# A change to a kernel

A Trainium2 kernel in raw Bass for eight cores. Each change is traced through the code before it is run; then its result is given, and at the end why.

## The inputs

From the reference program:

~~~python
D_MODEL = 1024
BATCH = 8
SEQ = 2048
DEPTH = 1
DEC_BATCH = 128
DEC_SEQ = 8
PAST_LEN = 16384
PAGE_SIZE = 128
D_MIX = D_MODEL
D_REC = D_MIX // 2
D_CONV = D_MIX - D_REC
H_REC = 4
DK = D_REC // H_REC
DV = D_REC // H_REC
CONV_W = 3
D_FF = 4 * D_MODEL
CHUNK = 64
N_MOD = 6
N_IN = 4 * D_REC + 3 * D_CONV
SPLITS = (D_REC, 2 * D_REC, 3 * D_REC, 4 * D_REC,
          4 * D_REC + D_CONV, 4 * D_REC + 2 * D_CONV)
EPS = 1e-6
kernel_name = "hymba_hgrn2_shortconv_adaln_step"
def setup_inputs(seed: int = 0) -> dict:
    key = jax.random.key(seed)
    ks = jax.random.split(key, 16)
    f32 = jnp.float32
    nrm = lambda k, shp, s: jax.random.normal(k, shp, f32) * s
    return {
        "x_prompt": nrm(ks[0], (BATCH, SEQ, D_MODEL), 1.0),
        "x_sample": nrm(ks[1], (DEC_BATCH, DEC_SEQ, D_MODEL), 1.0),
        "state_rec": nrm(ks[2], (DEPTH, DEC_BATCH, H_REC, DK, DV), 1.0),
        "state_conv": nrm(ks[3], (DEPTH, DEC_BATCH, CONV_W - 1, D_CONV), 1.0),
        "c_prompt": nrm(ks[4], (BATCH, D_MODEL), 1.0),
        "c_sample": nrm(ks[5], (DEC_BATCH, D_MODEL), 1.0),
        "lower_bounds": nrm(ks[6], (DEPTH + 1, D_REC), 0.1),
        "w_ada": nrm(ks[7], (DEPTH, D_MODEL, N_MOD * D_MODEL), 0.5 * D_MODEL ** -0.5),
        "b_ada": nrm(ks[8], (DEPTH, N_MOD * D_MODEL), 0.02),
        "w_in": nrm(ks[9], (DEPTH, D_MODEL, N_IN), D_MODEL ** -0.5),
        "w_conv": nrm(ks[10], (DEPTH, CONV_W, D_CONV), CONV_W ** -0.5),
        "g_onorm": 1.0 + nrm(ks[11], (DEPTH, D_REC), 0.02),
        "w_out": nrm(ks[12], (DEPTH, D_MIX, D_MODEL), D_MIX ** -0.5),
        "w_up": nrm(ks[13], (DEPTH, D_MODEL, D_FF), D_MODEL ** -0.5),
        "w_down": nrm(ks[14], (DEPTH, D_FF, D_MODEL), D_FF ** -0.5),
        "g_final": 1.0 + nrm(ks[15], (D_MODEL,), 0.02),
    }
~~~

## The kernel

This version passes the check below. Parts that the changes do not touch are left out, as marked.

~~~python
import math
from contextlib import ExitStack
import numpy as np
import concourse.bass as bass
import concourse.mybir as mybir
from concourse.ap import AP
from concourse.bass_utils import run_bass_kernel_spmd
F32 = mybir.dt.float32
BF16 = mybir.dt.bfloat16
ALU = mybir.AluOpType
AF = mybir.ActivationFunctionType
EPS = 1e-6
NCORES = 8
MSKP, MSKS, R8, IDF, NCF = 0, 128, 256, 272, 400
ENGS = ["pe", "act", "dve", "pool", "sp"]
class Buf:
    __slots__ = ("name", "w", "r", "lo", "hi", "al")
    def __init__(self, name, lo=None, hi=None):
        self.name = name
        self.w = None
        self.r = []
        self.lo = lo
        self.hi = hi
        self.al = None
class Chan:
    __slots__ = ("sem", "count", "name", "last")
    def __init__(self, name):
        self.name = name
        self.sem = None
        self.count = 0
        self.last = None
# ... lines 32 to 38 left out
    def phys(self):
        return (self.item or self.items[0]).t
    def __getitem__(self, k):
        return Lz(self, (("i", k),))
class Lz:
    __slots__ = ("v", "chain")
    def __init__(self, v, chain):
        self.v = v
        self.chain = chain
    def __getitem__(self, k):
        return Lz(self.v, self.chain + (("i", k),))
    def rearrange(self, pat, **kw):
        return Lz(self.v, self.chain + (("r", pat, kw),))
    def bitcast(self, dt):
        return Lz(self.v, self.chain + (("b", dt),))
    def ap(self):
        x = self.v.phys()
        for c in self.chain:
            if c[0] == "i":
                x = x[c[1]]
            elif c[0] == "r":
                x = x.rearrange(c[1], **c[2])
            else:
                x = x.bitcast(c[1])
        return x
def _r(x):
    return x.ap() if isinstance(x, Lz) else x
class Prog:
    def __init__(self, nc):
        self.nc = nc
        self.all = []
        self.ops = {e: [] for e in ENGS}
        self.chans = []
        self.bufs = {}
        self.auto = {}
        self.bias = 0
        self.pools = {}
        self.nv = 0
        self.lines = {}
        self.hist = {}
    def region(self, name, lo, hi):
        assert name not in self.bufs, name
        self.bufs[name] = Buf(name, lo, hi)
    def pool(self, name, tensors):
        self.pools[name] = []
        for k, (t, lo, hi) in enumerate(tensors):
            it = Item()
            it.pool, it.k, it.t, it.lo, it.hi = name, k, t, lo, hi
            it.busy, it.free_at, it.last, it.blocks = False, 0.0, [], set()
            self.pools[name].append(it)
    def take(self, name, sub=None, line=None):
        v = Virt()
# ... lines 91 to 101 left out
    def b(self, name):
        x = self.bufs.get(name)
        if x is None:
            x = self.bufs[name] = Buf(name)
        return x
    def aliases(self, x):
        if x.al is None:
            x.al = []
            if x.lo is not None:
                x.al = [y for y in self.bufs.values() if y is not x and y.lo is not None and y.lo < x.hi and x.lo < y.hi]
        return x.al
    def chan(self, name):
        c = Chan(name)
        self.chans.append(c)
        return c
    def chan_of(self, key):
        c = self.auto.get(key)
        if c is None:
            c = self.auto[key] = self.chan("a%d" % len(self.auto))
        return c
    def op(self, eng, fn, r=(), w=(), chan=None, prio=0, begun=()):
# ... lines 123 to 125 left out
        for lst in (r, w):
            nn = []
            for x in lst:
                if isinstance(x, Virt):
                    if x not in o.virt:
                        o.virt.append(x)
                        x.ops.append(o)
                    x = x.name
                nn.append(x)
            names.append(nn)
        o.rn, o.wn = names
        rd = [self.b(x) for x in o.rn]
# ... lines 138 to 159 left out
        def add(d):
            if d is not None:
                pre[d] = True
# ... lines 163 to 180 left out
        for bb in rd:
            if bb not in wt:
                bb.r.append(o)
        for bb in rd + wt:
            if bb.lo is not None:
                self.hist.setdefault(bb.name, []).append(o)
        for d in begun:
            pre.setdefault(d, False)
        o.deps = pre
        self.all.append(o)
        return o
    def arrange(self):
        LAT = {"pe": 0.27, "act": 0.17, "dve": 0.15, "pool": 0.17, "sp": 0.05}
        ALONE = {"pool": 0.33, "sp": 0.25, "act": 0.25}
        BOTH = {"pool": 0.195, "sp": 0.09, "act": 0.09}
# ... lines 196 to 199 left out
        for o in self.all:
            for d, full in o.deps.items():
                d.kids.append((o, full))
            for v in o.virt:
                v.left += 1
        guard = {}
        for its in self.pools.values():
            for it in its:
                if it.lo is not None:
# ... lines 209 to 213 left out
                    for o in it.blocks:
                        guard.setdefault(o, []).append(it)
        free = {e: 0.0 for e in ENGS}
        queue = {"sp": [], "pool": [], "act": []}
        pend = {e: [] for e in ENGS}
        for o in self.all:
            if o.left == 0:
                pend[o.eng].append(o)
        todo = len(self.all)
        t = 0.0
# ... lines 224 to 226 left out
        def item_for(v):
            best = None
            for it in v.items:
                if not it.busy and not it.blocks and it.free_at <= t + 1e-9 and (best is None or it.free_at < best.free_at):
                    best = it
            return best
        def can(o):
            return all(v.item is not None or ((v.prev is None or v.prev.item is not None) and item_for(v) is not None) for v in o.virt)
        def let(o, full):
            for k, f in o.kids:
                if f == full:
                    lat = (LAT[o.eng] if k.eng != o.eng else (0.0 if o.eng == "pe" else 0.08)) if full else 0.0
                    k.ready = max(k.ready, t + lat)
                    k.left -= 1
                    if k.left == 0:
                        pend[k.eng].append(k)
        def done(o):
            let(o, True)
            for v in o.virt:
                v.left -= 1
                if v.left == 0:
                    v.item.busy = False
                    v.item.free_at = t + 0.2
                    v.item.last = list(v.ops)
            for it in guard.get(o, ()):
                it.blocks.discard(o)
                it.free_at = t + 0.2
        while todo or ends or landing or any(queue.values()):
            for e in ENGS:
# ... lines 256 to 275 left out
                free[e] = t + o.cost
                self.ops[e].append(o)
                todo -= 1
                let(o, False)
                if o.chan is not None:
                    queue[e].append([t + o.cost + 1.0, o.nbytes / 1e6, o])
                else:
                    ends.append((t + o.cost, o))
            nxt = []
            nxt += [x[0] for x in ends] + [x[0] for x in landing]
            for e in ENGS:
                if pend[e]:
                    nxt.append(max(free[e], min(o.ready for o in pend[e])))
                    if free[e] > t:
                        nxt.append(free[e])
                    nxt += [o.ready for o in pend[e] if o.ready > t]
            for its in self.pools.values():
# ... lines 293 to 314 left out
            for q in queue.values():
                if q and q[0][0] <= t and q[0][1] <= 1e-9:
                    x = q.pop(0)
                    landing.append((t + 1.2, x[2]))
                    if q:
                        q[0][0] = max(q[0][0], t)
# ... lines 321 to 327 left out
    def final_wait(self, eng="sp"):
        self.last_wait = [(c, c.count * 16) for c in self.chans if c.count > 0]
    def emit(self):
        nc = self.nc
        place = {}
# ... lines 333 to 336 left out
        for e in ENGS:
            for o in self.ops[e]:
                last = {}
                kept = []
                for d in [d for d, full in o.deps.items() if full] + o.held:
                    if d.chan is not None:
                        kept.append(d)
                    elif d.eng != e or e != "pe":
                        if d.eng not in last or place[last[d.eng]] < place[d]:
                            last[d.eng] = d
                for d in last.values():
                    d.signal = True
                    kept.append(d)
                waits[o] = kept
        with ExitStack() as es:
            esem = {}
            for e in ["pe", "act", "dve", "pool"]:
                esem[e] = es.enter_context(nc.semaphore("sem_" + e))
            for c in self.chans:
                c.sem = es.enter_context(nc.semaphore("ch_" + c.name))
# ... lines 357 to 367 left out
                def wait(need):
                    for k, (sem, val) in need.items():
                        if waited.get(k, 0) < val:
                            h.wait_ge(sem, val)
                            waited[k] = val
# ... lines 373 to 387 left out
            def _(t):
                run("pe", t)
            @block.scalar
            def _(t):
                run("act", t)
            @block.vector
            def _(t):
                run("dve", t)
            @block.gpsimd
            def _(t):
                run("pool", t)
            @block.sync
            def _(t):
                run("sp", t)
def _c(fn, cost, nbytes=0):
    fn.cost = cost
    fn.nbytes = nbytes
    return fn
def _n(ap):
    return _r(ap).free_size()
def f_mm(specs):
    specs = list(specs)
    cost = sum(max((_n(r_) + 6) / 2400.0, 0.056) * (4 if _r(r_).dtype == F32 else 1) for (_, _, r_, _, _) in specs)
    def fn(e):
        ins = None
        for (o_, l_, r_, st, sp_) in specs:
            ins = e.matmul(_r(o_), lhsT=_r(l_), rhs=_r(r_), start=st, stop=sp_, skip_group_check=True)
        return ins
    return _c(fn, cost)
def f_tr(specs):
    specs = list(specs)
    def fn(e):
        ins = None
        for (o_, i_, id_) in specs:
            ins = e.transpose(out=_r(o_), in_=_r(i_), identity=id_)
        return ins
    return _c(fn, 0.06 * len(specs))
def f_act(out, in_, func, scale=None, bias=None, accum=None):
    kw = {}
    cost = 0.17 + _n(in_) * 0.000833
    if scale is not None:
        kw["scale"] = scale
        if not isinstance(scale, float):
            cost += 0.10
    if bias is not None:
        kw["bias"] = bias
        if not isinstance(bias, float):
            cost += 0.10
    if accum is not None:
        kw["accum_out"] = accum
        cost += 0.19
    return _c(lambda e: e.activation(out=_r(out), in_=_r(in_), func=func, **kw), cost)
def f_tt(out, in0, in1, op, pool=False):
    n = _n(out)
    return _c(lambda e: e.tensor_tensor(out=_r(out), in0=_r(in0), in1=_r(in1), op=op), 0.06 + n * 0.00237 if pool else 0.16 + n * 0.00104)
def f_ts(out, in0, s1, s2, op0, op1=None):
    cost = 0.24 + _n(out) * 0.0006
    if op1 is None:
        return _c(lambda e: e.tensor_scalar(out=_r(out), in0=_r(in0), scalar1=s1, scalar2=None, op0=op0), cost)
    return _c(lambda e: e.tensor_scalar(out=_r(out), in0=_r(in0), scalar1=s1, scalar2=s2, op0=op0, op1=op1), cost)
def f_stt(out, in0, scalar, in1, op0, op1):
    return _c(lambda e: e.scalar_tensor_tensor(out=_r(out), in0=_r(in0), scalar=scalar, in1=_r(in1), op0=op0, op1=op1), 0.22 + _n(out) * 0.00104)
def f_scan(out, d0, d1):
    return _c(lambda e: e.tensor_tensor_scan(out=out, data0=d0, data1=d1, initial=0.0, op0=ALU.mult, op1=ALU.add), 0.16 + _n(out) * 0.00208)
def f_copy(out, in_):
    return _c(lambda e: e.tensor_copy(out=_r(out), in_=_r(in_)), 0.12 + _n(out) * 0.0006)
def f_acopy(out, in_):
    return _c(lambda e: e.activation(out=_r(out), in_=_r(in_), func=AF.Copy), 0.17 + _n(in_) * 0.000833)
def f_dma(out, in_, issue=0.1, nbytes=None):
    if nbytes is None:
        nbytes = _r(out).size() * 4
    return _c(lambda e: e.dma_start(out=_r(out), in_=_r(in_)), issue, nbytes)
def f_memset(ap, val):
    return _c(lambda e: e.memset(ap, val), 0.1 + _n(ap) * 0.0006)
def build_program(report=None):
    nc = bass.Bass("TRN2", target_bir_lowering=False)
    def din(name, shape):
        return nc.dram_tensor(name, shape, F32, kind="ExternalInput").ap()
    def dout(name, shape):
        return nc.dram_tensor(name, shape, F32, kind="ExternalOutput").ap()
    xp_d = din("xp", [2048, 1024]); xs_d = din("xs", [128, 1024])
    srec_d = din("srec", [16, 4, 128, 128]); sconv_d = din("sconv", [16, 2, 512])
    cc_d = din("cc", [17, 1024]); lbnd_d = din("lbnd", [2, 512])
    wada_d = din("w_ada", [1024, 6144]); bada_d = din("b_ada", [6144])
    win_d = din("w_in", [1024, 3584]); wconv_d = din("w_conv", [3, 512]); gon_d = din("g_onorm", [512])
    wout_d = din("w_out", [1024, 1024]); wup_d = din("w_up", [1024, 4096]); wdn_d = din("w_down", [4096, 1024])
    gfin_d = din("g_final", [1024]); cF_d = din("constF", [128, NCF]); cB_d = din("constB", [128, 256])
    yp_d = dout("yp", [2048, 1024]); ys_d = dout("ys", [128, 1024]); recp_d = dout("recp", [4, 128, 128])
    convp_d = dout("convp", [2, 512]); recs_d = dout("recs", [16, 4, 128, 128]); convs_d = dout("convs", [16, 2, 512])
    x1_d = nc.dram_tensor("x1", [2176, 1024], F32, kind="Internal").ap()
    gate_d = nc.dram_tensor("gates", [2, 17, 1024], F32, kind="Internal").ap()
    P = Prog(nc)
    A = P.op
    es = ExitStack()
    es.enter_context(nc.allow_non_contiguous_dma(reason="small one-time strided vector loads / state rows"))
    cur = [(nc.sbuf_base + 63) // 32 * 32]
    top = nc.sbuf_usable_end
    def place(name, shape, dt=F32, parts=None, region=True):
        nb_ = (4 if dt == F32 else 2) * int(np.prod(shape[1:]))
        lo = cur[0]
        t = nc.alloc_sbuf_tensor_at(name, shape, dt, offset=lo)
        cur[0] = (lo + nb_ + 31) // 32 * 32
        assert lo + nb_ <= top, (name, lo + nb_ - top)
        if not region:
            pass
        elif parts is None:
            P.region(name, lo, lo + nb_)
        else:
            for i in range(parts):
                P.region(f"{name}_{i}", lo + nb_ * i // parts, lo + nb_ * (i + 1) // parts)
        return t
    def pooled(pool, n, shape, dt=F32):
        out = []
        for i in range(n):
            out.append((place(f"{pool}{i}", shape, dt, region=False), None, None))
        return out
    W = [place(f"W{i}", [128, 8, 512], BF16) for i in range(9)]
    cB = place("cB", [128, 256], BF16)
    ident = cB[:, 0:128]; onesb = cB[:, 128:256]
    one1 = place("one1", [128, 1])
    vecT = place("vecT", [128, 72]); lbv = place("lbv", [128, 4]); oml = place("oml", [128, 4]); noml = place("noml", [128, 4])
    badaT = vecT[:, 0:48]; lbT = vecT[:, 48:56].rearrange("p (r h) -> p r h", h=4)
    wcT = vecT[:, 56:68].rearrange("p (j c) -> p j c", c=4); gon = vecT[:, 68:72]
    modT = place("modT", [128, 32, 17])
    st = place("st", [128, 64])
    h0 = place("h0", [128, 8, 512], BF16, parts=16)
    xs_ = pooled("x", 3, [128, 1024])
    P.pool("nb", pooled("nb", 2, [128, 1024], BF16))
    P.pool("tmpo", pooled("tmpo", 2, [128, 512]))
    P.pool("sb", pooled("sb", 3, [128, 512], BF16))
    shared_end = cur[0]
    h1 = place("h1", [128, 8, 512], BF16, parts=16)
    v1 = place("v1", [128, 4, 512], BF16, parts=4)
    x_lo = cur[0]
    XA = [place(f"XA{i}", [128, 8, 512], BF16) for i in range(2)]
    x_hi = cur[0]
    cur[0] = x_lo
    hS = place("hS", [128, 8, 128], BF16, parts=8)
    cur[0] = x_lo
    vm = place("vm", [128, 4, 4, 128], BF16)
    mxS = place("mxS", [128, 8, 128], BF16, parts=8)
    vS = place("vS", [128, 512], BF16)
    qS = place("qS", [128, 512], BF16)
    ktS = place("ktS", [128, 512], BF16)
    gS = place("gS", [128, 512])
    SS = [place(f"SS{i}", [128, 512]) for i in range(2)]
    fXS = place("fXS", [128, 64])
    assert cur[0] <= x_hi, cur[0] - x_hi
    cur[0] = x_hi
    SS.append(place("SS2", [128, 512]))
    def fset(i):
        return (place(f"fA{i}", [128, 512]), place(f"fB{i}", [128, 512]), place(f"fC{i}", [128, 513]),
                place(f"fX{i}", [128, 8]), place(f"fG{i}", [128, 8]))
    def uset(i):
        return (place(f"qd{i}", [128, 512], BF16), place(f"kd{i}", [128, 512], BF16), place(f"kt{i}", [128, 512], BF16),
                place(f"sm{i}", [128, 512], BF16), place(f"R{i}", [128, 512]))
    v0 = place("v0", [128, 4, 512], BF16, parts=4)
    F = [fset(i) for i in range(2)]
    U_ = [uset(i) for i in range(2)]
    CV = [(place(f"csb{i}", [128, 512]), place(f"ub{i}", [128, 640])) for i in range(2)]
    SG = [place(f"sg{i}", [128, 512]) for i in range(2)]
    Sst = place("Sst", [128, 512], parts=4)
    Tt = [place(f"T{i}", [128, 128]) for i in range(2)]
    rs0 = place("rs0", [128, 512])
    cF = place("cF", [128, NCF])
    ucarry = place("ucarry", [128, 4, 2], parts=4); ucar = place("ucar", [128, 4, 32]); uco = place("uco", [128, 4, 32])
    scT = place("scT", [128, 8, 17], BF16)
    g_lo = cur[0]
    G1 = place("G1", [128, 1024])
    m0 = place("mx0", [128, 8, 512], BF16, parts=16)
    m1_lo = cur[0]
    m1 = place("mx1", [128, 8, 512], BF16, parts=16)
    mx = [m0, m1]
    vt = [v0, v1]
    mixer_end = cur[0]
    cur[0] = g_lo
    va = place("va", [128, 256], region=False)
    vb = place("vb", [128, 512], region=False)
    cur[0] = x_lo - 12288
    F += [fset(i) for i in (2, 3)]
    U_ += [uset(i) for i in (2, 3)]
    SG.append(place("sg2", [128, 512]))
    assert cur[0] <= x_hi, cur[0] - x_hi
    cur[0] = m1_lo
    CV.append((place("csb2", [128, 512]), place("ub2", [128, 514])))
    SG.append(place("sg3", [128, 512]))
    assert cur[0] <= mixer_end
    cur[0] = shared_end
    uT = [place(f"uT{i}", [128, 512], BF16) for i in range(12)]
    W += [place(f"W{i}", [128, 8, 512], BF16) for i in (9, 10)]
    x_at = cur[0]
    xs_.append((place("x3", [128, 1024], region=False), x_at, x_at + 4096))
    uT += [place(f"uT{i}", [128, 512], BF16) for i in range(12, 32)]
    P.pool("x", xs_)
    gfin_b = place("gfin", [128, 1024])
    G2 = place("G2", [128, 1024])
    W += [place(f"W{i}", [128, 8, 512], BF16) for i in range(11, 16)]
    if report is not None:
        report["mixer"] = top - mixer_end
        report["mlp"] = top - cur[0]
    P.pool("ps", [(es.enter_context(nc.psum_tensor(f"ps{i}", [128, 512], F32)), None, None) for i in range(8)])
    rot = {}
    def turn(key, items):
        i = rot.get(key, 0)
        rot[key] = i + 1
        return items[i % len(items)]
    def bank():
        return P.take("ps")
    def wv(w_ap, c0):
        return w_ap.rearrange("(k p) n -> p k n", p=128)[:, :, c0:c0 + 512]
    wdn_v = wdn_d.rearrange("(a k p) n -> a p k n", k=8, p=128)
    def load_w(dst, dname, src, prio=0):
        A("pool", f_dma(dst, src, issue=0.9, nbytes=1 << 21), w=dname, chan="auto", prio=prio)
    mx_all = lambda i: [f"mx{i}_{q}" for q in range(16)]
    ADA = {0: (W[7], ["W7"]), 1: (W[8], ["W8"]), 2: (mx[0], mx_all(0)), 3: (mx[1], mx_all(1)), 4: (W[7], ["W7"]), 5: (W[8], ["W8"])}
    for j, b_ in enumerate((10, 11, 6, 7, 8, 9)):
        ADA[b_] = (XA[j % 2], [f"XA{j % 2}"])
    cin = U_[0][4], U_[1][4]
    for i in range(2):
        A("sp", f_dma(cin[i][0:17, :], cc_d[:, i * 512:(i + 1) * 512]), w=[f"R{i}"], chan="auto")
    A("sp", f_dma(cF[:], cF_d[:, :]), w=["cF"], chan="auto")
    for j in (0, 2, 1, 3):
        t, names = ADA[j]
        load_w(t[:, :, :], names, wv(wada_d, j * 512))
        if j == 0:
            A("pool", f_dma(cB[:], cB_d[:, :], issue=0.9), w=["cB"], chan="auto")
    vloads = ((va[0:48, 0:128], bada_d.rearrange("(c p) -> c p", p=128)),
              (va[48:56, 0:128], lbnd_d.rearrange("r (h p) -> (r h) p", p=128)),
              (va[56:64, 0:128], wconv_d.rearrange("j (c p) -> (j c) p", p=128)[0:8]),
              (va[0:4, 128:256], wconv_d.rearrange("j (c p) -> (j c) p", p=128)[8:12]),
              (va[4:8, 128:256], gon_d.rearrange("(h p) -> h p", p=128)))
    for i, (dst, src) in enumerate(vloads):
        A("sp", f_dma(dst, src), w=[f"va{i}"], chan="auto")
    A("dve", f_memset(one1[:], 1.0), w=["one1"])
    A("dve", f_memset(st[:], 0.0), w=[f"st{i}" for i in range(51)])
    A("dve", f_memset(ucarry[:], 0.0), w=[f"ucarry_{i}" for i in range(4)])
    A("dve", f_memset(Sst[:], 0.0), w=[f"Sst_{i}" for i in range(4)])
    bk = bank()
    A("pe", f_tr([(bk[:, 0:64], va[0:64, 0:128], cF[0:64, IDF:IDF + 64]), (bk[:, 64:72], va[0:8, 128:256], cF[0:8, IDF:IDF + 8])]),
      r=[f"va{i}" for i in range(5)] + ["cF", "G1"], w=[bk])
    A("dve", f_copy(vecT[:, :], bk[:, 0:72]), r=[bk], w=["vecT"])
    for i in range(2):
        t = F[i][0][0:17, :]
        A("act", f_act(t, cin[i][0:17, :], AF.Exp, scale=-1.0), r=[f"R{i}"], w=[f"fA{i}"])
        A("act", f_act(t, t, AF.Ln, bias=1.0), r=[f"fA{i}"], w=[f"fA{i}"])
        A("act", f_act(t, t, AF.Exp, scale=-1.0), r=[f"fA{i}"], w=[f"fA{i}"])
        A("dve", f_tt(U_[i][1][0:17, :], cin[i][0:17, :], t, ALU.mult), r=[f"R{i}", f"fA{i}"], w=[f"kd{i}"])
    bk = bank()
    bkb = bk[:, :].bitcast(BF16)
    A("pe", f_tr([(bkb[:, j * 32:j * 32 + 17], U_[j // 4][1][0:17, (j % 4) * 128:(j % 4 + 1) * 128], cB[0:17, 0:17]) for j in range(8)]),
      r=["kd0", "kd1", "cB"], w=[bk])
    A("act", f_acopy(scT[:], bkb[:, 0:256].rearrange("p (a b) -> p a b", b=32)[:, :, 0:17]), r=[bk], w=["scT"])
    for i in range(4):
        A("dve", f_memset(F[i][2][:, 0:1], 0.0), w=[f"fC{i}"])
    A("dve", f_tt(lbv[:], lbT[:, 1, :], lbT[:, 0, :], ALU.subtract), r=["vecT"], w=["lbv"])
    A("act", f_act(lbv[:], lbv[:], AF.Exp), r=["lbv"], w=["lbv"])
    A("act", f_act(lbv[:], lbv[:], AF.Ln, bias=1.0), r=["lbv"], w=["lbv"])
    A("act", f_act(lbv[:], lbv[:], AF.Exp, scale=-1.0), r=["lbv"], w=["lbv"])
    A("dve", f_ts(oml[:], lbv[:], -1.0, 1.0, ALU.mult, ALU.add), r=["lbv"], w=["oml"])
    A("dve", f_ts(noml[:], oml[:], -1.0, None, ALU.mult), r=["oml"], w=["noml"])
    A("dve", f_ts(gon[:], gon[:], math.sqrt(128.0), None, ALU.mult), r=["vecT"], w=["vecT"])
    def mod_cols(b_):
        t, names = ADA[b_]
        grp = {0: 0, 1: 4, 2: 8, 3: 12, 6: 16, 7: 20, 8: 24, 9: 28}[b_]
        bk = bank()
        for cj in range(4):
            A("pe", f_mm([(bk[:, cj * 17:cj * 17 + 17], t[:, k, cj * 128:(cj + 1) * 128], scT[:, k, :], k == 0, k == 7) for k in range(8)]),
              r=names + ["scT"], w=[bk])
        mname = f"mod{grp // 4}"
        A("dve", f_tt(modT[:, grp:grp + 4, :], bk[:, 0:68].rearrange("p (a b) -> p a b", b=17),
                      badaT[:, b_ * 4:b_ * 4 + 4].unsqueeze(2).to_broadcast([128, 4, 17]), ALU.add), r=[bk, "vecT"], w=[mname])
        if b_ in (2, 3, 8, 9):
            A("dve", f_ts(modT[:, grp:grp + 4, :], modT[:, grp:grp + 4, :], 1.0, None, ALU.add), r=[mname], w=[mname])
    def gate_cols(b_):
        t, names = ADA[b_]
        half = b_ % 2
        bk = bank()
        row = P.take("tmpo")
        A("sp", f_dma(row[0:17, :], bada_d[b_ * 512:(b_ + 1) * 512].partition_broadcast(17)), r=names, w=[row], chan="auto")
        A("pe", f_mm([(bk[0:17, :], scT[:, k, :], t[:, k, :], k == 0, k == 7) for k in range(8)]), r=names + ["scT"], w=[bk])
        A("dve", f_tt(row[0:17, :], bk[0:17, :], row[0:17, :], ALU.add), r=[bk, row], w=[row])
        gi = 0 if b_ < 6 else 1
        A("sp", f_dma(gate_d[gi][:, half * 512:(half + 1) * 512], row[0:17, :], nbytes=34816), r=[row], w=[f"gate{gi}{half}"], chan="out")
    def gate_rows(gi, dst, dname):
        A("sp", f_dma(dst, gate_d[gi][0].partition_broadcast(128), nbytes=524288), r=[f"gate{gi}0", f"gate{gi}1"], w=[dname], chan="auto")
    def gate_rows_s(gi, dst, dname):
        A("sp", f_dma(dst, gate_d[gi][1:17].unsqueeze(1).to_broadcast([16, 8, 1024]), nbytes=524288),
          r=[f"gate{gi}0", f"gate{gi}1"], w=[dname], chan="auto")
    def norm_rows(src, sname, dst, dname, col, pool):
        c = st[:, col:col + 1]
        cn = f"st{col}"
        A("act", f_act(dst, src, AF.Square, accum=c), r=[sname, cn], w=[dname, cn])
        A("act", f_act(c, c, AF.Ln, scale=1.0 / 1024, bias=EPS), r=[cn], w=[cn])
        A("act", f_act(c, c, AF.Exp, scale=-0.5), r=[cn], w=[cn])
        if pool:
            A("pool", f_tt(dst, src, c.to_broadcast([128, 1024]), ALU.mult, pool=True), r=[sname, cn], w=[dname])
        else:
            A("act", f_act(dst, src, AF.Copy, scale=c), r=[sname, cn], w=[dname])
    def turned(rows, h, hname, jsh, sample=False):
        n = len(rows)
        col = rows[0][1]
        def dests(jg):
            js = range(jg * 4, jg * 4 + 4)
            return [f"hS_{j}" for j in js] if hname == "hS" else [f"{hname}_{2 * j + col // 256}" for j in js]
        for jg in range(2):
            bk = bank()
            tb = bk[:, :].bitcast(BF16)
            A("pe", f_tr([(tb[:, jj * 256 + i * 128:jj * 256 + (i + 1) * 128], t[:, (jg * 4 + jj) * 128:(jg * 4 + jj + 1) * 128], ident)
                          for i, (t, _) in enumerate(rows) for jj in range(4)]), r=[t for t, _ in rows] + ["cB"], w=[bk] + dests(jg))
            mods = [f"mod{jsh // 4 + jg}", f"mod{jsh // 4 + 2 + jg}"]
            if sample:
                tmp = P.take("tmpo")
            for jj in range(4):
                j = jg * 4 + jj
                c0 = rows[0][1]
                src = tb[:, jj * 256:jj * 256 + 128 * n]
                if not sample:
                    A("dve", f_ts(h[:, j, c0:c0 + 128 * n], src, modT[:, jsh + 8 + j, 0:1], modT[:, jsh + j, 0:1], ALU.mult, ALU.add),
                      r=[bk] + mods, w=[f"{hname}_{2 * j + (c0 // 256)}"])
                else:
                    seq = lambda q: modT[:, q, 1:17].unsqueeze(2).to_broadcast([128, 16, 8])
                    v = lambda q: q.rearrange("p (s t) -> p s t", t=8)
                    dst = h[:, j, c0:c0 + 128]
                    dn = f"{hname}_{j}" if hname == "hS" else f"{hname}_{2 * j}"
                    tq = tmp[:, jj * 128:(jj + 1) * 128]
                    A("dve", f_tt(v(tq), v(src), seq(jsh + 8 + j), ALU.mult), r=[bk] + mods, w=[tmp])
                    A("dve", f_tt(v(dst), v(tq), seq(jsh + j), ALU.add), r=[tmp] + mods, w=[dn])
    def x_rows(s):
        return xs_d[:, :] if s == 16 else xp_d[s * 128:(s + 1) * 128, :]
    def normed(subs, h, hname, jsh, get, col0):
        for p0 in range(0, len(subs), 2):
            rows = []
            for s in subs[p0:p0 + 2]:
                x = get(s)
                k = P.take("nb")
                norm_rows(x[:, :], x, k[:, :], k, col0 + s, 4 <= s < 16 and col0 == 0)
                rows.append((k, subs.index(s) * 128))
            turned(rows, h, hname, jsh, sample=subs[0] == 16)
    def norm1(subs, h, hname, after=(), xs=(0, 1)):
        def get_x(s):
            x = P.take("x", xs, "norm")
            A("sp", f_dma(x[:, :], x_rows(s)), r=after, w=[x], chan="auto")
            return x
        normed(subs, h, hname, 0, get_x, 0)
    SLOT = {"f": 0, "i": 1, "q": 2, "g": 3, "C": 4, "H": 5, "B": 6}
    WCOL = {"q": 0, "f": 512, "i": 1024, "g": 1536, "B": 2048, "C": 2560, "H": 3072}
    class Tile_:
        pass
    def make_tile(kind, subs, slot, first=False):
        t = Tile_()
        t.kind = kind
        t.subs = subs
        t.first = first
        t.nh = 4 if kind == "s" else 1
        t.nt = 512 // t.nh
        t.ns = t.nt // 128
        if kind == "s":
            t.h, t.hn = hS, [f"hS_{j}" for j in range(8)]
            t.v = [(vS[:, :], "vS")]
            t.mix = lambda j: mxS[:, j, :]
            t.mixn = lambda j: [f"mxS_{j}"]
            t.rows = [lambda j: mxS[:, j, :]]
        else:
            hh, hn = ((h0, "h0"), (h1, "h1"))[slot]
            t.h = hh
            t.hn = [f"{hn}_{q}" for q in range(16)]
            t.v = [(vt[slot][:, q, :], f"v{slot}_{q}") for q in range(4)]
            t.mix = lambda j: mx[slot][:, j, :]
            t.mixn = lambda j: [f"mx{slot}_{2 * j}", f"mx{slot}_{2 * j + 1}"]
            t.rows = [lambda j, c=128 * q: mx[slot][:, j, c:c + 128] for q in range(4)]
        return t
    def proj(t, which, hs):
        bk = bank()
        w_ = W[SLOT[which]]
        for i, h in enumerate(hs):
            A("pe", f_mm([(bk[:, i * t.nt:(i + 1) * t.nt], w_[:, k, h * 128:(h + 1) * 128], t.h[:, k, :], k == 0, k == 7)
                          for k in range(8)]), r=[f"W{SLOT[which]}"] + t.hn, w=[bk])
        return bk
    def per(t, hs, f):
        for i, h in enumerate(hs):
            f(slice(i * t.nt, (i + 1) * t.nt), h)
    def values(t):
        for q in range(t.ns):
            bk = bank()
            A("pe", f_mm([(bk[:, :], t.h[:, k, 128 * q:128 * (q + 1)], W[SLOT["i"]][:, k, :], k == 0, k == 7) for k in range(8)]),
              r=[f"W{SLOT['i']}"] + t.hn, w=[bk])
            A("act", f_acopy(t.v[q][0], bk[:, :]), r=[bk], w=[t.v[q][1]])
    cs = lambda z: slice(z * 128, (z + 1) * 128)
    def unit(t, hs, si, ci, gi):
        smp = t.kind == "s"
        h = hs[0]
        (a, b, c, x, g8), (q_, k_, kt_, sm_, R_) = F[si], U_[si]
        an, bnm, cn, xn, gn = f"fA{si}", f"fB{si}", f"fC{si}", f"fX{si}", f"fG{si}"
        qn, kn, ktn, smn, Rn = f"qd{si}", f"kd{si}", f"kt{si}", f"sm{si}", f"R{si}"
        s_, sn = SG[gi], f"sg{gi}"
        if smp:
            x, xn, q_, qn, kt_, ktn, s_, sn = fXS, "fXS", qS, "qS", ktS, "ktS", gS, "gS"
# ... lines 785 to 839 left out
        SC = bank()
# ... lines 841 to 843 left out
        TR = bank()
# ... lines 845 to 849 left out
        O = bank()
        if not smp:
            U = bank()
# ... lines 853 to 866 left out
        else:
# ... lines 868 to 871 left out
            for n_, (g, z) in enumerate([(g, z) for g in range(4) for z in range(4)]):
# ... lines 873 to 875 left out
                A("sp", f_dma(S3, srec_d[4 * g:4 * g + 4, z].rearrange("s k v -> k s v")), r=["hS_0"], w=[Sn], chan="auto")
                Sb = P.take("sb")
                A("act", f_acopy(Sb[:, :], S_[:]), r=[Sn, qn], w=[Sb])
                col = lambda s: z * 128 + (4 * g + s) * 8
                A("pe", f_mm([(O[:, col(s):col(s) + 8], Sb[:, cs(s)], q_[:, col(s):col(s) + 8], False, n_ == 15) for s in range(4)]), r=[Sb, qn], w=[O])
                U = bank()
                A("pe", f_mm([(U[:, :], kt_[32 * g:32 * g + 32, cs(z)], vm[32 * g:32 * g + 32, z, :, :], True, True)]), r=[ktn, "vm", Sn], w=[U])
                A("dve", f_tt(S_[:], S_[:], U[:, :], ALU.add), r=[Sn, U], w=[Sn])
                A("pool", f_tt(S3, S3, x[:, z * 16 + 4 * g:z * 16 + 4 * g + 4].unsqueeze(2).to_broadcast([128, 4, 128]), ALU.mult, pool=True),
                  r=[Sn, xn], w=[Sn])
                A("sp", f_dma(recs_d[4 * g:4 * g + 4, z].rearrange("s k v -> k s v"), S3, nbytes=262144), r=[Sn], chan="out")
        sq = P.take("sb")
        A("act", f_act(sq[:, :], O[:, :], AF.Square), r=[O], w=[sq])
        SQ = bank()
        A("pe", f_mm([(SQ[:, :], onesb, sq[:, :], True, True)]), r=[sq, "cB"], w=[SQ])
        rs = P.take("tmpo") if smp else rs0
        rn = rs if smp else "rs0"
        A("act", f_act(rs[:, :], SQ[:, :], AF.Ln, bias=128.0 * EPS), r=[SQ], w=[rn])
        A("act", f_act(rs[:, :], rs[:, :], AF.Exp, scale=-0.5), r=[rn], w=[rn])
        A("dve", f_tt(rs[:, :], O[:, :], rs[:, :], ALU.mult), r=[O, rn], w=[rn])
        per(t, hs, lambda sl, h: A("dve", f_stt(t.mix(h), rs[:, sl], gon[:, h:h + 1], s_[:, sl], ALU.mult, ALU.mult),
                                   r=[rn, "vecT", sn], w=t.mixn(h)))
    def mixed(t, xs=(1, 2), after=2):
        names = [nm for j in range(8) for nm in t.mixn(j)]
        for q, s in enumerate(t.subs):
            x = P.take("x", xs, "mix")
            ld = A("sp", f_dma(x[:, :], x_rows(s)), r=t.mixn(after), w=[x], chan="auto")
            if t.kind == "s":
                gx = P.take("x", xs, "mix")
                gate_rows_s(0, gx[:, :], gx)
                gn = gx
            else:
                gx, gn = G1, "G1"
            for dh in range(2):
                bk = bank()
                A("pe", f_mm([(bk[:, :], t.rows[q](j), W[7 + dh][:, j, :], j == 0, j == 7) for j in range(8)]), r=[f"W{7 + dh}"] + names, w=[bk], begun=[ld])
                o = P.take("tmpo")
                half = slice(dh * 512, (dh + 1) * 512)
                A("dve", f_tt(o[:, :], bk[:, :], gx[:, half], ALU.mult), r=[bk, gn, x], w=[o])
                A("pool", f_tt(x[:, half], x[:, half], o[:, :], ALU.add, pool=True), r=[x, o], w=[x])
            A("sp", f_dma(x1_d[s * 128:(s + 1) * 128, :], x[:, :], nbytes=524288), r=[x], w=[f"x1_{s}"], chan="out")
    def conv_state(src, sname, nr, dst):
        bk = bank()
        A("pe", f_tr([(bk[0:nr, cc * 128:(cc + 1) * 128], src[:, cc, 0:nr], cF[:, IDF:IDF + 128]) for cc in range(4)]), r=sname + ["cF"], w=[bk])
        o = P.take("tmpo")
        A("act", f_acopy(o[0:nr, :], bk[0:nr, :]), r=[bk], w=[o])
        A("sp", f_dma(dst, o[0:nr, :], nbytes=nr * 2048), r=[o], chan="out")
    def load_x1(s, sub=(0,), after=()):
        x = P.take("x", sub, "norm" if sub == (0,) else "mix")
        A("sp", f_dma(x[:, :], x1_d[s * 128:(s + 1) * 128, :]), r=[f"x1_{s}"] + list(after), w=[x], chan="auto")
        return x
    def norm2(subs, h, hname, after=()):
        normed(subs, h, hname, 16, lambda s: load_x1(s, (0,), after), 17)
    WUP = [9, 10, 1, 0, 3, 4, 5, 2]
    WDN = [[6, 11, 12, 13], [14, 15, 7, 8]]
    def up(subs, h, hname):
        n = len(subs) * 128
        hn = [f"{hname}_{2 * j + q}" for j in range(8) for q in range((n + 255) // 256)]
        for fc in range(32):
            bk = bank()
            wi = WUP[fc // 4]
            A("pe", f_mm([(bk[:, 0:n], W[wi][:, k, (fc % 4) * 128:(fc % 4 + 1) * 128], h[:, k, 0:n], k == 0, k == 7) for k in range(8)]),
              r=[f"W{wi}"] + hn, w=[bk])
            rl = P.take("sb")
            A("act", f_act(rl[:, 0:n], bk[:, 0:n], AF.Relu), r=[bk], w=[rl])
            A("dve", f_tt(uT[fc][:, 0:n], rl[:, 0:n], bk[:, 0:n], ALU.mult), r=[rl, bk], w=[f"uT{fc}"])
    def down_mm(bk, q, dh, a):
        wi = WDN[dh][a]
        A("pe", f_mm([(bk[:, :], uT[a * 8 + j][:, q * 128:(q + 1) * 128], W[wi][:, j, :], a == 0 and j == 0, a == 3 and j == 7) for j in range(8)]),
          r=[f"W{wi}"] + [f"uT{a * 8 + j}" for j in range(8)], w=[bk])
    def down_out(bk, dh, x):
        o = P.take("tmpo")
        half = slice(dh * 512, (dh + 1) * 512)
        A("dve", f_tt(o[:, :], bk[:, :], G2[:, half], ALU.mult), r=[bk, "G2", x], w=[o])
        A("pool", f_tt(x[:, half], x[:, half], o[:, :], ALU.add, pool=True), r=[x, o], w=[x])
    def finish(s, x):
        col = 34 + s
        c, cn = st[:, col:col + 1], f"st{col}"
        k = P.take("nb")
        A("act", f_act(k[:, :], x[:, :], AF.Square, accum=c), r=[x, cn], w=[k, cn])
        A("act", f_act(c, c, AF.Ln, scale=1.0 / 1024, bias=EPS), r=[cn], w=[cn])
        A("act", f_act(c, c, AF.Exp, scale=-0.5), r=[cn], w=[cn])
        A("dve", f_stt(x[:, :], x[:, :], c, gfin_b[:], ALU.mult, ALU.mult), r=[x, cn, "gfin"], w=[x])
        yd = ys_d[:, :] if s == 16 else yp_d[s * 128:(s + 1) * 128, :]
        A("sp", f_dma(yd, x[:, :], nbytes=524288), r=[x], chan="out")
    def win(which):
        load_w(W[SLOT[which]][:, :, :], [f"W{SLOT[which]}"], wv(win_d, WCOL[which]))
    def ada(b_):
        t, names = ADA[b_]
        load_w(t[:, :, :], names, wv(wada_d, b_ * 512))
        if b_ in (4, 5, 10, 11):
            gate_cols(b_)
        else:
            mod_cols(b_)
    def wup(i):
        load_w(W[WUP[i]][:, :, :], [f"W{WUP[i]}"], wv(wup_d, i * 512))
    def wdn(dh, a):
        load_w(W[WDN[dh][a]][:, :, :], [f"W{WDN[dh][a]}"], wdn_v[a][:, :, dh * 512:(dh + 1) * 512])
    for b_ in (0, 2, 1, 3):
        mod_cols(b_)
    T = [make_tile("p", [4 * i, 4 * i + 1, 4 * i + 2, 4 * i + 3], i % 2, i == 0) for i in range(4)]
    TS = make_tile("s", [16], 0)
    norm1(T[0].subs, h0, "h0")
    for which in "fiqgCHB":
        win(which)
    A("sp", f_dma(vb[0:32, :], sconv_d.rearrange("s j c -> (s j) c")), w=["vb"], chan="auto")
    bk = bank()
    A("pe", f_tr([(bk[:, cc * 128:cc * 128 + 32], vb[0:32, cc * 128:(cc + 1) * 128], cF[0:32, IDF:IDF + 32]) for cc in range(4)]),
      r=["vb", "cF", "G1"], w=[bk])
    A("dve", f_copy(ucar[:], bk[:, :].rearrange("p (c t) -> p c t", t=128)[:, :, 0:32]), r=[bk], w=["ucar"])
    def mixer(t, mid=None):
        values(t)
        for i in range(4):
            if t.first:
                unit(t, [i], i, i % 3, i)
            else:
                unit(t, [i], i % 2, i % 2, i % 2)
            if mid is not None and i in mid:
                mid[i]()
    mixer(T[0], mid={3: lambda: norm1(T[1].subs, h1, "h1", ["W2"], (0, 1, 2))})
    for b_ in (4, 5):
        ada(b_)
    gate_rows(0, G1[:], "G1")
    for dh in range(2):
        load_w(W[7 + dh][:, :, :], [f"W{7 + dh}"], wv(wout_d, dh * 512))
    def sample():
        norm1([16], hS, "hS")
        values(TS)
        unit(TS, [0, 1, 2, 3], 0, 0, 0)
        conv_state(uco, ["uco"], 32, convs_d.rearrange("s j c -> (s j) c"))
    mixer(T[1], mid={0: sample, 1: lambda: norm1(T[2].subs, h0, "h0", ["W6"])})
    mixed(T[0])
    mixed(TS)
    for b_ in (10, 11, 6, 7, 8, 9):
        ada(b_)
    mixer(T[2], mid={1: lambda: norm1(T[3].subs, h1, "h1")})
    mixed(T[1])
    for i in range(2):
        wup(i)
    mixer(T[3], mid={1: lambda: norm2(T[0].subs, h0, "h0")})
    for i in range(2, 8):
        wup(i)
    conv_state(ucarry, [f"ucarry_{c}" for c in range(4)], 2, convp_d[:, :])
    A("sp", f_dma(recp_d.rearrange("h k v -> k h v"), Sst[:, :].rearrange("k (h v) -> k h v", v=128), nbytes=262144), r=[f"Sst_{h}" for h in range(4)], chan="out")
    mixed(T[2], (1, 2, 3), 0)
    mixed(T[3], (1, 2, 3), 0)
    for dh in range(2):
        for a in range(4):
            wdn(dh, a)
    gate_rows(1, G2[:], "G2")
    A("sp", f_dma(gfin_b[:], gfin_d.partition_broadcast(128)), w=["gfin"], chan="auto")
    tiles = [t.subs for t in T] + [[16]]
    for ti, subs in enumerate(tiles):
        up(subs, h0, "h0")
        if ti + 1 < len(tiles):
            norm2(tiles[ti + 1], h0, "h0", ["uT28"])
        if subs == [16]:
            gate_rows_s(1, G2[:], "G2")
        if ti == 0:
            xs = [load_x1(s, None, ["uT28"]) for s in subs]
            for dh in range(2):
                acc = [bank() for _ in subs]
                for a in range(4):
                    for q, s in enumerate(subs):
                        down_mm(acc[q], q, dh, a)
                for q, s in enumerate(subs):
                    down_out(acc[q], dh, xs[q])
            for q, s in enumerate(subs):
                finish(s, xs[q])
        else:
            for q, s in enumerate(subs):
                x = load_x1(s, (1, 2, 3), ["uT28"])
                for dh in range(2):
                    bk = bank()
                    for a in range(4):
                        down_mm(bk, q, dh, a)
                    down_out(bk, dh, x)
                finish(s, x)
    span = P.arrange()
    if report is not None:
        report["prog"] = P
        report["span"] = span
    P.final_wait("sp")
    P.emit()
    es.close()
    return nc
def _consts():
    cf = np.zeros((128, NCF), np.float32)
    p = np.arange(128)
    s_, t_ = p[:, None], p[None, :]
    cf[:, MSKP:MSKP + 128] = (t_ >= s_).astype(np.float32)
    cf[:, MSKS:MSKS + 128] = ((s_ // 8 == t_ // 8) & (t_ >= s_)).astype(np.float32)
    for c in range(4):
        cf[:, R8 + c] = (p // 8 % 4 == c)
    cf[:, IDF:IDF + 128] = np.eye(128, dtype=np.float32)
    cb = np.zeros((128, 256), np.float32)
    cb[:, 0:128] = np.eye(128, dtype=np.float32)
    cb[:, 128:256] = 1.0
    return cf, cb
_CACHE = {}
def kernel(x_prompt, x_sample, state_rec, state_conv, c_prompt, c_sample, lower_bounds, w_ada, b_ada,
           w_in, w_conv, g_onorm, w_out, w_up, w_down, g_final):
    f = lambda a: np.ascontiguousarray(np.asarray(a, dtype=np.float32))
    x_prompt, x_sample, state_rec, state_conv = f(x_prompt), f(x_sample), f(state_rec), f(state_conv)
    c_prompt, c_sample = f(c_prompt), f(c_sample)
    if "nc" not in _CACHE:
        _CACHE["nc"] = build_program()
    nc = _CACHE["nc"]
    cf, cb = _consts()
    shared = dict(lbnd=f(lower_bounds), w_ada=f(w_ada)[0], b_ada=f(b_ada)[0], w_in=f(w_in)[0], w_conv=f(w_conv)[0],
                  g_onorm=f(g_onorm)[0], w_out=f(w_out)[0], w_up=f(w_up)[0], w_down=f(w_down)[0], g_final=f(g_final),
                  constF=cf, constB=cb)
    in_maps = []
    for c in range(NCORES):
        m = dict(shared)
        m["xp"] = x_prompt[c]
        m["xs"] = np.ascontiguousarray(x_sample[16 * c:16 * (c + 1)].reshape(128, 1024))
        m["srec"] = np.ascontiguousarray(state_rec[0, 16 * c:16 * (c + 1)])
        m["sconv"] = np.ascontiguousarray(state_conv[0, 16 * c:16 * (c + 1)])
        m["cc"] = np.ascontiguousarray(np.concatenate([c_prompt[c:c + 1], c_sample[16 * c:16 * (c + 1)]], axis=0))
        in_maps.append(m)
    res = run_bass_kernel_spmd(nc, in_maps, core_ids=list(range(NCORES)))
    R = res.results
# ... lines 1099 to 1107 left out
~~~

## The check

Each version is built for the chip and then run in the instruction-level simulator with its race detector on. The run must end, and the outputs must be finite and agree with the reference within bounds. A version can fail by a data race, a semaphore race, a deadlock, NaN or inf, wrong values, a read of memory that it has not written, or a refusal by the build. The simulator fills memory that was never written with NaN and refuses most reads of bytes that still belong to an earlier tile.

## Change 1, to the kernel above

~~~diff
--- before.py
+++ after.py
@@ -501,7 +501,9 @@
         for i in range(n):
             out.append((place(f"{pool}{i}", shape, dt, region=False), None, None))
         return out
-    W = [place(f"W{i}", [128, 8, 512], BF16) for i in range(9)]
+    W = [place(f"W{i}", [128, 8, 512], BF16) for i in range(7)]
+    w7_lo = cur[0]
+    W += [place(f"W{i}", [128, 8, 512], BF16) for i in (7, 8)]
     cB = place("cB", [128, 256], BF16)
     ident = cB[:, 0:128]; onesb = cB[:, 128:256]
     one1 = place("one1", [128, 1])
@@ -563,14 +565,16 @@
     cur[0] = g_lo
     va = place("va", [128, 256], region=False)
     vb = place("vb", [128, 512], region=False)
-    cur[0] = x_lo - 12288
+    cur[0] = w7_lo
     F += [fset(i) for i in (2, 3)]
+    SG.append(place("sg2", [128, 512]))
+    assert cur[0] <= w7_lo + 16384
+    cur[0] = x_lo
     U_ += [uset(i) for i in (2, 3)]
-    SG.append(place("sg2", [128, 512]))
+    SG.append(place("sg3", [128, 512]))
     assert cur[0] <= x_hi, cur[0] - x_hi
     cur[0] = m1_lo
     CV.append((place("csb2", [128, 512]), place("ub2", [128, 514])))
-    SG.append(place("sg3", [128, 512]))
     assert cur[0] <= mixer_end
     cur[0] = shared_end
     uT = [place(f"uT{i}", [128, 512], BF16) for i in range(12)]
@@ -637,7 +641,7 @@
     A("pe", f_tr([(bkb[:, j * 32:j * 32 + 17], U_[j // 4][1][0:17, (j % 4) * 128:(j % 4 + 1) * 128], cB[0:17, 0:17]) for j in range(8)]),
       r=["kd0", "kd1", "cB"], w=[bk])
     A("act", f_acopy(scT[:], bkb[:, 0:256].rearrange("p (a b) -> p a b", b=32)[:, :, 0:17]), r=[bk], w=["scT"])
-    for i in range(4):
+    for i in range(2):
         A("dve", f_memset(F[i][2][:, 0:1], 0.0), w=[f"fC{i}"])
     A("dve", f_tt(lbv[:], lbT[:, 1, :], lbT[:, 0, :], ALU.subtract), r=["vecT"], w=["lbv"])
     A("act", f_act(lbv[:], lbv[:], AF.Exp), r=["lbv"], w=["lbv"])
@@ -973,6 +977,8 @@
         load_w(W[WDN[dh][a]][:, :, :], [f"W{WDN[dh][a]}"], wdn_v[a][:, :, dh * 512:(dh + 1) * 512])
     for b_ in (0, 2, 1, 3):
         mod_cols(b_)
+    for i in (2, 3):
+        A("dve", f_memset(F[i][2][:, 0:1], 0.0), w=[f"fC{i}"])
     T = [make_tile("p", [4 * i, 4 * i + 1, 4 * i + 2, 4 * i + 3], i % 2, i == 0) for i in range(4)]
     TS = make_tile("s", [16], 0)
     norm1(T[0].subs, h0, "h0")
@@ -992,7 +998,7 @@
                 unit(t, [i], i % 2, i % 2, i % 2)
             if mid is not None and i in mid:
                 mid[i]()
-    mixer(T[0], mid={3: lambda: norm1(T[1].subs, h1, "h1", ["W2"], (0, 1, 2))})
+    mixer(T[0], mid={2: lambda: norm1(T[1].subs, h1, "h1", ["W3"], (0, 1, 2))})
     for b_ in (4, 5):
         ada(b_)
     gate_rows(0, G1[:], "G1")
~~~

### Trace

1. The diff, hunk by hunk.
- Hunk 1 splits the list of `W` tiles so that `w7_lo` records where `W7` starts; `W7` and `W8` follow as before.
- Hunk 2 moves `fset(2)`, `fset(3)` and `sg2` to `w7_lo`, over `W7`/`W8`. It moves `uset(2)`, `uset(3)` and `sg3` to `x_lo`, over `XA0`/`XA1`. `csb2` and `ub2` stay at `m1_lo`.
- Hunk 3 limits the early memset of column 0 of `fC{i}` to i = 0, 1.
- Hunk 4 adds the memsets of `fC2` and `fC3` after the four `mod_cols` calls.
- Hunk 5 moves `norm1(T[1])` from after unit 3 of `T[0]` to after unit 2, and its x loads read `W3` in place of `W2`.

2. Do the `W` addresses shift? Each `W` is 8·512·2 = 8192 bytes, a multiple of 32. The split comprehension places 0 to 6, then 7 and 8, with no allocation between them. `W[7]` and `W[8]` keep their index, name and address, and cover w7_lo+0..8192 and +8192..16384.

3. Bytes at `w7_lo`. `fset` takes 2048 (fA), 2048 (fB), 2052 rounded to 2080 (fC), 32 (fX) and 32 (fG), which is 6240. Two sets end at 12480, and `sg2` ends at 14528, under 16384. Set 2 lies in `W7`. `fA3` lies at 6240..8288 and so straddles `W7` and `W8`. `fC2` starts at 4096, and `fC3` at 6240+4096 = 10336, inside `W8`. The assertion holds and `cB`, the next tile, is untouched.

4. Bytes at `x_lo`. `uset` is 4·1024 + 2048 = 6144, two are 12288, and `sg3` ends at 14336. `x_hi - x_lo` is 2·8192 = 16384, so that assertion holds. At `m1_lo` only `csb2` (2048) and `ub2` (2056 rounded to 2080) remain, in 8192 bytes. No high-water mark grows, because every moved tile is an overlay.

5. Do list indices still match names? `SG` starts with sg0, sg1; `sg2` is appended after `F`, then `sg3` after `U_`. `SG[2]` is `sg2` and `SG[3]` is `sg3`, as `s_, sn = SG[gi], f"sg{gi}"` needs. `F[2]`, `F[3]`, `U_[2]`, `U_[3]` and `CV[2]` also agree. The first tile calls `unit(t, [i], i, i % 3, i)`, which reaches si = 3, ci = 2, gi = 3; all exist.

6. Are the new overlays known to the dependency tracker? `place` calls `P.region(name, lo, hi)` for each, and `aliases` selects every buffer with `y.lo < x.hi and x.lo < y.hi`. It caches its result, so a region registered after the first `A(...)` could be missed. Every `place` stands before the first `A(...)` (the `cin` loads), so the list for `W7` holds fA2, fB2, fC2, fX2, fG2, fA3, and that for `W8` holds fA3, fB3, fC3, fX3, fG3, sg2. The body of `op` that consumes this list is partly left out; it is not changed by the diff.

7. Does a weight load destroy the zero in column 0 of `fC2`/`fC3`? Writers of `W7`: the load of ADA block 0 in the opening loop, `ada(4)` after `mixer(T[0])`, and the wout load. `W8` has block 1, `ada(5)` and wout. The opening loads and their readers `mod_cols(0)`, `mod_cols(1)` precede the new memset loop in program order. Between it and `mixer(T[0])` come `norm1` and `win` for "fiqgCHB", which fill slots 0 to 6 only. The zeros therefore reach units 2 and 3. Left at the old place, after the opening loads were traced, the memset would have spoiled `mod_cols` data; hunk 4 avoids exactly that.

8. Memset against weight reads, the other direction. `mod_cols(0)` reads under `r=names` = `["W7"]`, on PE, and the memset writes `fC2` on DVE. They meet through the alias, and `emit` keeps a wait for `d.eng != e or e != "pe"`. The ACT/DVE writes of fA2, fA3 and sg2 in units 2 and 3 meet the same readers. A same-engine DVE dependency also gets a wait, which matters since the Trainium skill (VectorE page) says the drain does not make a same-engine read-after-write safe.

9. Refill of `W7`/`W8`. `ada(4)` traces `load_w` with `w=["W7"]` after all of `mixer(T[0])`, so readers and writers of fA2..fA3 are its predecessors. `ada(5)` does the same for fA3..sg2. Could a later unit still use those tiles? For `t.first` false the call is `unit(t, [i], i % 2, i % 2, i % 2)`, and `sample` passes 0, 0, 0. Sets 2 and 3 and sg2, sg3 are dead once `T[0]` ends, before wout is needed by `mixed`.

10. The `x_lo` overlay. `hS` takes 0..2048, `vm` 0..4096, `mxS` to 6144, `vS`, `qS`, `ktS` to 9216, `gS` to 11264, `SS0` to 13312, `SS1` to 15360, `fXS` to 15616. All are regions overlapping `qd2`..`sg3`, and are first written in `sample`, traced in `mixer(T[1])`. The state load into `SS0` reads `hS_0` and writes `SS0`, whose aliases include the parts of set 3 and `sg3`. A DMA writing under a live `R3` would be a race, yet `R3` has a region name and is earlier in program order.

11. The moved `norm1(T[1])`. Does it write memory unit 3 uses? Its targets are x slots 0..2, the nb pool, PSUM banks, `st` columns 4..7 and `h1`. `h1` spans shared_end..+8192, and previously lay beneath F set 2 and part of 3. After hunk 2 nothing of unit 3 lies there: set 3 is in `W7`/`W8`, `U_[3]` at `x_lo`, `CV[0]` elsewhere. The other aliases of `h1` are `uT0` to `uT7`, written only in the MLP. `T[0]` reads `h0`, so its projections are unaffected.

12. Does `W3` exist by then? Slot g is 3 and `win` loads it before the mixer. The read only orders the x load behind it; the loads need no data from it. No cycle arises: nothing in loading `W3` depends on `T[1]` rows.

13. Could pool slots deadlock with the new order? The "norm" line still runs T0, T1, then sample. The T1 transposes take a bank, and need nb rows, `cB` and free `h1`; none waits for unit 3. If unit 3 has to wait for those banks, the chain ends at DRAM loads into x slots 0..2. `take` and parts of `arrange` are left out, so this rests on the printed `can`. The guarded slot `x3` sits at shared_end+28672 = `x_hi`, over `SS2` and `fA0`, neither moved.

14. Operands. The new memsets are `[128,1]` fp32 in SBUF on DVE at a 32-byte-aligned start, the same form as those for sets 0 and 1. No new channel name, PSUM layout or dtype appears.

15. Forecast. Spaces fit, names agree with indices, and zeros are placed after the last weight reader and before the first unit. The riskiest new access is the `fC2`/`fC3` memset over `W7`/`W8`; it closes with the placement after `for b_ in (0, 2, 1, 3): mod_cols(b_)` and with the region test in `aliases`. The remaining doubt lies in hidden lines of `op`, `take` and `arrange`. A pass is expected.

Verdict before the run: it passes the check (chance of passing: 92 in 100).

### Result

The version passed the check. It also gave the right result on a Trainium2 chip.

## Why change 1 passed

A near version read memory that it had not written, or went out of bounds:

~~~text
RuntimeError: Attempt to read data for sbuf tensor W7_50 (id: 13) accessed memory that's potentially conflicting with
  - fC2_129 (line 488, 
~~~

From that version to this one:

~~~diff
--- before.py
+++ after.py
@@ -642,5 +642,5 @@
       r=["kd0", "kd1", "cB"], w=[bk])
     A("act", f_acopy(scT[:], bkb[:, 0:256].rearrange("p (a b) -> p a b", b=32)[:, :, 0:17]), r=[bk], w=["scT"])
-    for i in range(4):
+    for i in range(2):
         A("dve", f_memset(F[i][2][:, 0:1], 0.0), w=[f"fC{i}"])
     A("dve", f_tt(lbv[:], lbT[:, 1, :], lbT[:, 0, :], ALU.subtract), r=["vecT"], w=["lbv"])
@@ -978,4 +978,6 @@
     for b_ in (0, 2, 1, 3):
         mod_cols(b_)
+    for i in (2, 3):
+        A("dve", f_memset(F[i][2][:, 0:1], 0.0), w=[f"fC{i}"])
     T = [make_tile("p", [4 * i, 4 * i + 1, 4 * i + 2, 4 * i + 3], i % 2, i == 0) for i in range(4)]
     TS = make_tile("s", [16], 0)
~~~

Sets 2 and 3 of the unit scratch now lie over `W7` and `W8`, which first carry ADA blocks 0 and 1. The place that could most easily break is the start-up zero of `F[i][2][:, 0:1]`. By recount `fC2` starts 4096 bytes into `W7`, so its four bytes are columns 0 and 1 of row block k = 4. `fC3` starts 2144 bytes into `W8`, columns 48 and 49 of k = 2.

The near version kept `for i in range(4):` there, after the opening weight loads and before `mod_cols`. The memset on those bytes came between the load and the matmul reads, and the message names that pair: a read of `W7_50` conflicting with `fC2_129`. Region tracking can order those accesses, but program order was itself wrong, so the weights would already be overwritten. The same clash of `fC3` with `W8` likely follows; not run.

This version zeroes only sets 0 and 1 early and puts `for i in (2, 3):` after `for b_ in (0, 2, 1, 3): mod_cols(b_)`. The last early reader of `W7` and `W8` is then traced before the memset, and the next load into them, `ada(4)` and `ada(5)`, after `mixer(T[0])`. The rule comes from the code's layout and trace order, and the message confirms it.

The trace in hindsight. The forecast was right. Step 7 decided it: the old memset place "would have spoiled `mod_cols` data", which the near run shows for `W7`.

Step 7's list of writers ending "and wout" is short: `WDN` also ends in 7, 8, so `wdn(1, 2)` and `wdn(1, 3)` load them, much later.

Step 10, "All are regions overlapping `qd2`..`sg3`": `fXS` is at 15360..15616, past the end of `sg3` at 14336.

Step 13, "over `SS2` and `fA0`": `v0` is placed before `F`, so the 4096 bytes of `x3` cover `SS2` and `v0_0`, `v0_1`.

None of these changes the outcome. Steps 6 and 13 rested partly on left-out lines of `op`, `take` and `arrange`; the pass settles those doubts for this version, and the separate chip run gave the right result.

To carry over. When scratch tiles are moved onto a weight tile, trace any one-time initialisation of the scratch against the weight's load and its last read in program order. Tracked aliases order accesses but do not repair an initialisation traced between the two.
